# A change to a kernel

A Trainium2 kernel in raw Bass. Each change is traced through the code before it is run; then its result is given, and at the end why.

## The inputs

From the reference program:

~~~python
D_MODEL = 2048
BATCH = 1
SEQ = 512
DEPTH = 1
DEC_BATCH = 8
DEC_SEQ = 1
PAST_LEN = 4096
PAGE_SIZE = 128
EPS = 1e-6
NEG_INF = -1e30
MIX_WIDTH = D_MODEL
A_GROUPS = 4
A_DIM = 128
A_WIDTH = A_GROUPS * A_DIM
CHUNK = 128
B_HEADS = 16
B_KV_HEADS = 2
B_HEAD_DIM = 64
GQA = B_HEADS // B_KV_HEADS
B_WIDTH = B_HEADS * B_HEAD_DIM
B_KV_WIDTH = B_KV_HEADS * B_HEAD_DIM
WINDOW = 128
N_BUCKETS = 32
MAX_DISTANCE = 128
C_HEADS = 4
C_QK_DIM = 64
C_V_DIM = 128
C_QK_WIDTH = C_HEADS * C_QK_DIM
C_WIDTH = C_HEADS * C_V_DIM
MLSTM_CHUNK = 64
IN_SPLITS = (A_WIDTH, A_WIDTH, B_WIDTH, B_KV_WIDTH, B_KV_WIDTH,
             C_QK_WIDTH, C_QK_WIDTH, C_WIDTH, C_WIDTH, C_HEADS, C_HEADS)
IN_WIDTH = sum(IN_SPLITS)
IN_OFFSETS = tuple(int(o) for o in np.cumsum(IN_SPLITS)[:-1])
D_FF = 5632
CONV_W = 3
kernel_name = "hybrid_sgu_swa_mlstm_convffn_step"
~~~

The reference program's inputs, by name, type and shape:

~~~text
x_prompt: float32 [1, 512, 2048]
x_sample: float32 [8, 1, 2048]
cache_swa_k: float32 [1, 8, 128, 2, 64]
cache_swa_v: float32 [1, 8, 128, 2, 64]
state_mlstm_C: float32 [1, 8, 4, 64, 128]
state_mlstm_n: float32 [1, 8, 4, 64]
state_mlstm_m: float32 [1, 8, 4]
state_ffn_conv: float32 [1, 8, 2, 11264]
rel_bias: float32 [32, 16]
norm1: float32 [1, 2048]
w_in: float32 [1, 2048, 3848]
a_v_gain: float32 [1, 512]
a_spatial_w: float32 [1, 4, 128, 128]
a_spatial_b: float32 [1, 4, 128]
b_q_gain: float32 [1, 64]
b_k_gain: float32 [1, 64]
b_sinks: float32 [1, 16]
c_gate_bias: float32 [1, 8]
c_h_gain: float32 [1, 512]
w_out: float32 [1, 2048, 2048]
norm2: float32 [1, 2048]
w_up: float32 [1, 2048, 11264]
ffn_conv_w: float32 [1, 3, 11264]
ffn_conv_b: float32 [1, 11264]
w_down: float32 [1, 5632, 2048]
~~~

## The kernel

This version passes the check below. Parts that the changes do not touch are left out, as marked.

~~~python
from contextlib import ExitStack
import numpy as np
import concourse.bass as bass
from concourse import mybir
F32 = mybir.dt.float32
F32R = mybir.dt.float32r
ACT = mybir.ActivationFunctionType
ALU = mybir.AluOpType
AX_X = mybir.AxisListType.X
P = 128
D = 2048
KC = D // P
T = 512
S = 8
# ... lines 15 to 27 left out
Z_CQ, Z_CK, Z_CV, Z_AV, Z_BK, Z_BV, Z_BQ, Z_CO, Z_AU, Z_N = 0, 2, 4, 8, 12, 13, 14, 22, 26, 30
# ... lines 29 to 41 left out
    at, total = {}, 0
    for name in seq:
        at[name] = total
# ... lines 45 to 70 left out
def hybrid_layer(nc, io):
# ... lines 72 to 74 left out
    class Region:
# ... lines 76 to 79 left out
        def take(self, name, shape, dt=F32):
            size = int(np.prod(shape[1:])) * 4
            size = (size + 31) // 32 * 32
            assert self.at + size <= self.end, (name, self.at + size - self.end)
            t = nc.alloc_sbuf_tensor_at(name, shape, dt, offset=self.at)
            self.at += size
            return t
# ... lines 87 to 128 left out
    zT = z1.take("zT", [P, Z_N, N])
# ... lines 130 to 134 left out
    ps = ctx.enter_context(nc.psum_tensor("ps", [P, 8, 512], F32))
# ... lines 136 to 174 left out
    def unit_dst(u, down):
        if down:
            return raw[:, u, :].rearrange("p (c n) -> p c n", c=GC)
        return raw[:, u, :].rearrange("p (c n) -> p c n", c=KC)
    BANK_A, BANK_B, BANK_C, BANK_D = 4, 0, 6, 2
    BLOCKS = [0, 4, 3, 5, 1, 2, 6]
    BANKS = [[BANK_B, BANK_A, BANK_C, BANK_D, BANK_B, BANK_A, BANK_C], [BANK_D, BANK_A, BANK_C, BANK_B, BANK_D, BANK_A, BANK_C]]
    WEIGHTS = [("a", 0, 0), ("s", 1), ("s", 0), ("s", 2), ("a", 0, 1), ("s", 3), ("a", 1, 1)]
    SUM_MADE = {1: 2, 2: 2, 3: 3, 5: 4}
    E_SLOT = [0, 4, 3, 5]
    def down_bank(m, p, last=False):
        return BANKS[0 if last and m == 3 else m % 2][p]
    def raw_block(slot, r, k):
        return raw[:, slot, :].rearrange("p (s i g r n) -> p s r i g n", s=2, i=2, g=2, r=2)[:, k, r]
    def four(t):
        return t.rearrange("p (i g n) -> p i g n", i=2, g=2)
    def down_weights(p, slot):
        if WEIGHTS[p][0] == "s":
            return four(sums[:, WEIGHTS[p][1], :])
        return raw_block(slot, WEIGHTS[p][1], WEIGHTS[p][2])
    def ring(t, k):
        return t[:, k, :, :].rearrange("p (i g) n -> p i g n", i=2)
    def e_half(t, j):
        return t[:, :, E_SLOT[j], :]
    block = ctx.enter_context(nc.Block())
    r_ssq = Region(keep.at, 2 * N * 4)
    ssq = keep.take("ssq", [P, 2, N])
    rs_end = keep.at
    bbc = r_ssq.again().take("bbc", [P, 4, P])
    v8 = r_ssq.take("v8", [8, 512])
    k8 = r_ssq.take("k8", [8, 256])
    ssum = rs1
    cX = r_x.again()
    gi = cX.take("gi", [4, 8, N])
    cH = Region(gi_start := r_x.start, 6 * N * 4)
    gf = nc.alloc_sbuf_tensor_at("gf", [36, 4, N], F32, offset=gi_start)
    dmat = cH.take("dmat", [P, 1280])
    pmat = cH.take("pmat", [P, 1280])
    tmpm = cH.take("tmpm", [P, T])
    vtok = cX.take("vtok", [P, NB, 4, P + 1])
    kw = cX.take("kw", [P, NB, 4, 64])
    qab = cX.take("qab", [P, T])
    den = cX.take("den", [P, T])
    cout = z1.take("cout", [P, 2, P + 1])
    ct = z1.take("ct", [P, 12, 4])
    rden = z1.take("rden", [P, NB])
    cs = z1.take("cs", [P, 2, 16])
    emts = z1.take("emts", [P, 32])
    kws = z1.take("kws", [P, 2, S])
    ns = z1.take("ns", [P, 2 * S])
    nq = z1.take("nq", [P, 2, S])
    hs = z1.take("hs", [P, 3, 32])
    m0 = z1.take("m0", [4, S])
    gs = z1.take("gs", [4, 2, S])
    dsq = z1.take("dsq", [P, 18, S])
    dvar = z1.take("dvar", [P, 18, S])
    w00 = z1.take("w00", [P, 4])
    asmp = z1.take("asmp", [P, 4, S])
    nX = r_x.again()
    nsq = nX.take("nsq", [P, 4, T])
    head_rows = nX.take("head_rows", [P, 2, T])
    cst = nX.take("cst", [P, 2 * S, P])
    nX = Region(r_x.end - 8704, 8704)
    nsqa = Region(nX.at, 8192).take("nsqa", [P, 4, T])
    vnt = Region(nX.at, 8192).take("vnt", [P, NB, 4, P])
    vm = nX.take("vm", [8, 2, S * P])
    def tiles_of_z(first, count):
        return Region(r_z.start + first * N * 4, count * N * 4)
    nsqb = [tiles_of_z(Z_AU + i, 1).take(f"nsqb{i}", [P, T]) for i in range(2)]
    nvar = [tiles_of_z(Z_AU + 2 + i, 1).take(f"nvar{i}", [P, T]) for i in range(2)]
    vtb = zT[:, Z_BV, 0:T].rearrange("p (j n) -> p j n", j=NB)
# ... lines 246 to 252 stand in the diff
    qb_ = bS.take("qb_", [P, S, 16])
    s_t = bS.take("s_t", [P, P])
    s_s = bS.take("s_s", [P, 129])
    bias_s = bS.take("bias_s", [P, P])
    p_t = bS.take("p_t", [P, P])
    kv8 = bS.take("kv8", [8, 2, P])
    ktb = bS.take("ktb", [P, P])
    sinkbc = z1.take("sinkbc", [P, 16])
    mxn = z1.take("mxn", [P, 4, 2, 4])
    bsink = z1.take("bsink", [P, 1])
    mx8 = z1.take("mx8", [P, 4])
    ax = r_act.again().take("ax", [P, 2, 8, N], F32R)
    r_bx = Region(r_act.start + ACTB // 2, ACTB // 2)
    bx = r_bx.again().take("bx", [P, 2, 8, N], F32R)
    bL = r_bx.again()
    kc_ = tiles_of_z(Z_CK, 2).take("kc_", [P, S, P])
    vc_ = bL.take("vc_", [P, S, P])
    vn8 = Region(rs_end - 2 * N * 4 + 2048, 2048).take("vn8", [8, 512])
    fA = Region(rs_end - 2 * N * 4, r_act.end - rs_end + 2 * N * 4)
    sums = fA.take("sums", [P, 4, 4 * P])
    qacc = fA.take("qacc", [P, 8, NH])
    g_hi = fA.take("g_hi", [P, 2, PIECES, NH], F32R)
    g_lo = fA.take("g_lo", [P, 2, PIECES, NH], F32R)
    zg = fA.take("zg", [P, N + 2])
    za = fA.take("za", [P, N + 2])
    cg = fA.take("cg", [P, N])
    ca = fA.take("ca", [P, N])
    gm0 = fA.take("gm0", [P, N])
    gm1 = fA.take("gm1", [P, N])
    gm2 = fA.take("gm2", [P, N])
    r_tmix = Region(fA.at, 4 * NH * 4)
    tmix = fA.take("tmix", [P, 4, NH])
    gm3 = r_tmix.take("gm3", [P, N])
    ztail = fA.take("ztail", [P, 2 * FC, S + 2])
    cpar = fA.take("cpar", [P, 2, GC, 20])
    par_rows = Region(sel_at, 4 * 4 * P + N * 4).take("par_rows", [20, 2, GC * P])
    fZ = r_z.again()
    ytok = fZ.take("ytok", [P, NB, D])
    ytok8 = fZ.take("ytok8", [S, D])
    TT = 11
    TROWS = (S + 2) * TT
    trow = fZ.take("trow", [TROWS, 2 * FC // TT, P])
    sems = {}
    def s(name):
        if name not in sems:
            sems[name] = sem(name)
        return sems[name]
    bias_in = [sem("bias_in0"), sem("bias_in1")]
    begins = sem("begins")
    slice_mm = sem("slice_mm")
    slice_read = sem("slice_read")
    XB5 = 5
    NORM_QUARTER = 1
    OUT_RAW = 16 * (Z_N // 2)
    RAW_MORE = 48 * (KC // 2)
# ... lines 308 to 313 stand in the diff
    dense_in = {m: d for d, m in enumerate(DENSE)}
    x_early = 11
    EARLY_STORES = 12
    DIAG = [0, 512, 896, 1152]
    SCORE_AT = [(5, 0), (6, 0), (7, 0), (6, 384)]
    USED_IN = 4 + 4 * Z_N
    USED_OUT = 4 + 4 * U_FFN
    class Chain:
        def __init__(self, eng, semaphore):
            self.eng, self.sem, self.n = eng, semaphore, 0
        def __call__(self, ins):
            self.n += 1
            ins.then_inc(self.sem, 1)
            self.eng.wait_ge(self.sem, self.n)
    out_count = [0]
    def store(eng, dst, src):
        out_count[0] += 16
        eng.dma_start(dst, src).then_inc(out_done, 16)
    def begun(eng):
        eng.sem_inc(begins)
    def heads_of(ap, q):
        return ap.rearrange("p (k q b) -> p q k b", q=2, b=S)[:, q]
    LAST_SLICE = 29
    NORMS = 9
    def b_tile(k):
        return (Z_BQ + k - 1, GBQ) if k else (Z_BK, GBK)
    TOKEN_HEADS = 3
    head_of = {SLICE0 + 4 + 2 * h: h for h in range(TOKEN_HEADS)}
    norm_of = {b_tile(k)[0] + 2: k for k in range(NORMS)}
    def square_act(act, k):
        if k == 0:
            act.wait_ge(s("rel_out"), 16)
            act.wait_ge(g_mm, 1)
        act.wait_ge(z_free, b_tile(k)[0] + 3)
        if k >= 2:
            act.wait_ge(s("norm_mm"), k - 1)
        nc.scalar.activation(nsqb[k % 2][:], zT[:, b_tile(k)[0], 0:T], ACT.Square).then_inc(s("norm_sq"), 1)
    def root_act(act, k):
        act.wait_ge(s("norm_var"), k + 1)
        nc.scalar.activation(nvar[k % 2][:], nvar[k % 2][:], ACT.Sqrt).then_inc(s("norm_root"), 1)
    def norm_pe(pe, u):
        k = norm_of[u]
        pe.wait_ge(z_free, u + 2)
        pe.wait_ge(s("norm_sq"), k + 1)
        nc.tensor.matmul(ps[:, 2 * ((u + 1) % 2), :], pairones[:], nsqb[k % 2][:], start=True, stop=True)\
            .then_inc(s("norm_mm"), 1)
    def norm_dve(dve, u, link):
        k = norm_of[u]
        tile, gain = b_tile(k)
        var = nvar[k % 2]
        dve.wait_ge(s("norm_mm"), k + 1)
        if k >= 2:
            dve.wait_ge(s("norm_out"), k - 1)
        nc.vector.tensor_scalar(var[:], ps[:, 2 * ((u + 1) % 2), :], 1.0 / 64, EPS, ALU.mult, ALU.add)\
            .then_inc(s("norm_var"), 1)
        dve.wait_ge(s("norm_root"), k + 1)
        link(nc.vector.reciprocal(var[:], var[:]))
        nc.vector.scalar_tensor_tensor(out=zT[:, tile, 0:T], in0=zT[:, tile, 0:T], scalar=vecs[:, gain:gain + 1],
                                       in1=var[:], op0=ALU.mult, op1=ALU.mult).then_inc(s("norm_out"), 1)
    @block.tensor
    def _(pe):
        def unit_mm(q0, bank, before=None):
            for k in range(4):
                pe.wait_ge(w_lo, q0 + (k + 1))
                if before is not None:
                    before(k)
                tile_mm(k, bank, whi, wlo)
        def tile_mm(k, bank, w_h, w_l, x_h=None, x_l=None):
            x_h, x_l = x_h or act_hi, x_l or act_lo
            for kind, (w, x) in enumerate(((w_h, x_h), (w_h, x_l), (w_l, x_h))):
                for c in range(4):
                    for h in range(2):
# ... lines 386 to 460 left out
        unit_mm(4, 2, before=turn_norm)
# ... lines 462 to 594 left out
                pe.wait_ge(slice_read, g - SLICE0)
            if g < SLICE0 + 2:
                mm = keys_and_values(g)
            elif g < SLICE0 + 10:
                h = (g - SLICE0 - 2) // 2
                mm = outputs(h) if (g - SLICE0) % 2 else scores(h)
            else:
                mm = late(g)
            mm.then_inc(slice_mm, 1)
        slice_pe(SLICE0)
        for u in range(SLICE0 + 1, Z_N):
            pe.wait_ge(z_free, u + 1)
            if u - 1 in norm_of:
                pe.wait_ge(s("norm_var"), norm_of[u - 1] + 1)
            if u - 1 in head_of:
                pe.wait_ge(s("c_head"), head_of[u - 1] + 1)
            def between(k):
                if k == NORM_QUARTER and u in norm_of:
                    norm_pe(pe, u)
                if k == NORM_QUARTER + 1 and u in head_of:
                    turn_head(u, head_of[u])
            unit_mm(4 * u, 2 * (u % 2), before=between)
            slice_pe(u)
        def dense(d):
            u, k = U_OUT + d // 4, d % 4
            late, tile, half = d >= 2 * KC, 2 * (d // 4) + k % 2, k // 2
            if half == 0:
                if tile < 2:
                    pe.wait_ge(z_free, Z_N + 1 + tile)
                elif tile < KC + 2:
                    pe.wait_ge(s("o_half"), tile - 1)
                else:
                    pe.wait_ge(z_free, Z_N + 1 + tile - KC)
            pe.wait_ge(s("b_lo") if late else (s("a_lo") if half else s("c_lo")), 4 + 4 * half if late else 4)
            pe.wait_ge(w_lo, 4 * u + (k + 1))
            half_tile(k, half, bx if late else ax)
        def half_tile(k, half, x):
            b = 2 * (k % 2)
            for kind, (w, p) in enumerate(((whi, 0), (whi, 1), (wlo, 0))):
                for c in range(4):
                    for h in range(2):
                        mm = nc.tensor.matmul(ps[:, b + h, 0:NH], w[:, k, c, :],
                                              x[:, p, 4 * half + c, h * NH:(h + 1) * NH],
                                              start=(half == 0 and kind == 0 and c == 0),
                                              stop=(half == 1 and kind == 2 and c == 3))
            mm.then_inc(w_used, 1)
        def sample(m):
            if m == 2:
                pe.wait_ge(s("a_mix"), 2)
                pe.wait_ge(s("kc_in"), 16 * 2)
                for b in range(S):
                    t = nc.tensor.transpose(ps[:, 4 + b // 4, (b % 4) * P:(b % 4 + 1) * P], kc_[:, b, :], ident[:])
                t.then_inc(s("b_kct"), 1)
            if m == 3:
                pe.wait_ge(slice_read, LAST_SLICE - SLICE0 + 1)
                pe.wait_ge(s("b_kct_read"), 2)
                pe.wait_ge(s("b_q8"), 1)
                for b in range(S):
                    mm = nc.tensor.matmul(ps[:, 6, b * 16:b * 16 + 16], kct[:, b, :], qb_[:, b, :], start=True, stop=True)
                mm.then_inc(s("b_s8"), 1)
            if m == 4:
                pe.wait_ge(s("b_s8_read"), 1)
                nc.tensor.transpose(ps[:, 7, 0:P], s_t[:], ident[:]).then_inc(s("b_s8t"), 1)
            if m == 6:
                pe.wait_ge(s("b_p8"), 1)
                nc.tensor.transpose(ps[:, 7, 0:P], s_s[:, 0:P], ident[:]).then_inc(s("b_p8t"), 1)
            if m == 7:
                pe.wait_ge(s("b_p8t_read"), 1)
                pe.wait_ge(s("vc_in"), 16 * 2)
                for b in range(S):
                    mm = nc.tensor.matmul(ps[:, 7, b * 16:b * 16 + 16], vc_[:, b, :], p_t[:, b * 16:b * 16 + 16],
                                          start=True, stop=True)
# ... lines 667 to 677 stand in the diff
            pe.wait_ge(s("b_prob"), n + 1)
            if n:
                pe.wait_ge(s("b_pt"), n)
            for r in range(2):
                for kb in range(0 if n % 4 else 1, 2):
                    t = nc.tensor.transpose(ps[:, 6, (2 * r + kb) * P:(2 * r + kb + 1) * P],
# ... lines 684 to 704 stand in the diff
        dense(2 * KC + 3)
        with pe.Fori(1, KC // 2) as j:
            for k in range(4):
                if k < 2:
                    pe.wait_ge(z_free, j * 2 + (Z_N + 1 + k))
                pe.wait_ge(w_lo, j * 4 + (4 * U_LATE + k + 1))
                half_tile(k, k // 2, bx)
        def up_mm(q0, bank, before=None):
            for k in range(4):
                pe.wait_ge(w_lo, q0 + (k + 1))
                if before is not None:
                    before(k)
                tile_mm(k, bank, whi, wlo, h2_hi, h2_lo)
        def down_mm(q0, d0):
            for k in range(4):
                pe.wait_ge(w_lo, q0 + (k + 1))
                pe.wait_ge(s("d_add"), d0 + (k + 1))
                b = 4 + 2 * (k % 2)
                for c in range(4):
                    if k == 0 and isinstance(d0, int) and d0 == 0:
                        pe.wait_ge(s("g_lo"), (NG - 1) * 6 + c + 1)
                    for kind, (w, x) in enumerate(((whi, g_hi), (whi, g_lo), (wlo, g_hi))):
                        for h in range(2):
                            mm = nc.tensor.matmul(ps[:, b + h, 0:NH], w[:, k, c, :], x[:, h, E_SLOT[c], :],
                                                  start=(kind == 0 and c == 0), stop=(kind == 2 and c == 3))
                mm.then_inc(w_used, 1)
                yield k
        def down_unit(odd, q, l, ev, read_x, read_y):
            for p in range(PIECES):
                k, bank = p % 4, BANKS[odd][p]
                pe.wait_ge(w_hi, q + (p + 1))
                pe.wait_ge(s("d_ev"), ev + ((4, 6, 7, 7)[p] - PIECES if p < 4 else p - 3))
                if p == 0:
                    pe.wait_ge(z_free, read_x)
                elif p == 3:
                    pe.wait_ge(z_free, read_y)
                for kind, (w, x) in enumerate(((whi, g_hi), (whi, g_lo), (wlo, g_hi))):
                    if kind == 2:
                        pe.wait_ge(w_lo, l + (p + 1))
                    for i in range(2):
                        for g in range(2):
                            mm = nc.tensor.matmul(ps[:, bank + g, 0:NH], w[:, k, 2 * i + g, :], x[:, i, BLOCKS[p], :],
                                                  start=(kind == 0 and i == 0), stop=(kind == 2 and i == 1))
                mm.then_inc(w_used, 1)
        def first_up(k):
            pe.wait_ge(s("h2_lo"), 13 + k)
        def sum_squares():
            pe.wait_ge(s("o_sum"), KC)
            for h in range(2):
                mm = nc.tensor.matmul(ps[:, 4 + h, 0:NH], ones[:], ssum[:, h * NH:(h + 1) * NH], start=True, stop=True)
            mm.then_inc(s("o_sum_mm"), 1)
        def turn_params(grp, d0):
            pe.wait_ge(s("par_in"), grp * 48 + 48)
            if d0 is not None:
                pe.wait_ge(s("d_ev"), d0 + 2)
                begun(pe)
            for c in range(2 * GC):
                t = nc.tensor.transpose(ps[:, 6, 20 * c:20 * c + 20], par_rows[:, c // GC, (c % GC) * P:(c % GC + 1) * P],
                                        ident[0:20, 0:20])
            t.then_inc(s("par_turn"), 1)
        def up_units(q0, use0, j, before=None, params=None):
            for u in range(2):
                pe.wait_ge(z_free, use0 + (2 * j + u + 1))
                up_mm(q0 + 4 * u, 2 * u, before if u == 0 else None)
                if before is not None and u == 0:
                    sum_squares()
                if params is not None and u == (0 if before is None else 1):
                    turn_params(*params)
        up_units(4 * U_FFN, U_FFN, 0, first_up, (0, None))
        for j in range(1, GC):
            up_units(4 * U_FFN + 8 * j, U_FFN, j)
        def up_unit(u, l, read):
# ... lines 777 to 840 left out
    def _(act):
# ... lines 842 to 854 left out
        for row, name in ((40, "b_q_gain"), (41, "b_k_gain")):
# ... lines 856 to 871 left out
        for i, c in enumerate(K_ORDER):
            nc.scalar.activation(act_hi[:, c, :], xT[:, c, :], ACT.Copy, scale=vecs[:, G1 + c:G1 + c + 1]).then_inc(h_hi, 1)
# ... lines 874 to 880 left out
        nc.scalar.activation(brow[:], ps[0:16, 5, P:T], ACT.Copy, scale=8.0).then_inc(s("rel_read"), 1)
# ... lines 882 to 897 left out
        link(nc.scalar.activation(gf[32:36, 2, :], gf[32:36, 1, :], ACT.Exp, scale=-1.0))
# ... lines 899 to 901 left out
        nc.scalar.activation(gi[:, 7, :], gi[:, 4, :], ACT.Exp, scale=-1.0)
# ... lines 903 to 948 left out
        def late(g):
# ... lines 950 to 973 left out
            if g == 26:
                act.wait_ge(s("c_num8_read"), 1)
                act.wait_ge(z_free, Z_BQ + 8 + 2)
# ... lines 977 to 980 left out
        def gate_act(first):
            act.wait_ge(z_free, first + 2 + 2)
            nc.scalar.activation(zT[:, first:first + 2, :], zT[:, first:first + 2, :], ACT.Gelu).then_inc(s("a_gelu"), 1)
        def slice_act(g):
            act.wait_ge(slice_mm, g - SLICE0 + 1)
            if g < SLICE0 + 2:
                yield from values(g)
            elif g < SLICE0 + 10:
                h = (g - SLICE0 - 2) // 2
                yield from (outputs(h) if (g - SLICE0) % 2 else decays(h))
                if g == 20:
                    yield from after_heads()
            else:
                yield from late(g)
        def new_keys():
            nc.scalar.activation(kv8[:], ps[0:S, 6, 128:384].rearrange("p (a n) -> p a n", a=2), ACT.Copy)
            nc.scalar.activation(ktb[:], ps[:, 6, 0:P], ACT.Copy)
            nc.scalar.activation(vn8[:], ps[0:S, 7, :], ACT.Copy).then_inc(s("b_kv"), 1)
        def mix_hi(tile, c, name):
            nc.scalar.activation(ax[:, 0, c, :], zT[:, tile, :], ACT.Copy).then_inc(s(name), 1)
        def out_hi(d):
            u, k = U_OUT + d // 4, d % 4
            q_hi(4 * u + k, k, u % 2, OUT_RAW + 64 * ((u - U_OUT) // 2 + 1))
        for g in range(SLICE0, LAST_SLICE):
            work = slice_act(g)
            next(work, None)
            for k in range(4):
                u = g + 2
                if u < U_OUT:
                    q_hi(4 * u + k, k, u % 2, 16 * (u // 2) + 16)
                else:
                    out_hi(k)
                next(work, None)
                if k == 1 and g + 1 in norm_of:
                    root_act(act, norm_of[g + 1])
                if k == 2 and g + 2 in norm_of:
                    square_act(act, norm_of[g + 2])
            for _ in work:
                pass
        act.wait_ge(w_used, USED_IN)
        for c in range(4):
            act.wait_ge(s("c_mix"), c + 1)
            mix_hi(Z_CO + c, c, "c_hi")
        gate_act(Z_AU + 2)
        for c in range(4):
            if c == 2:
                out_hi(4)
            act.wait_ge(s("a_mix"), c + 1)
            mix_hi(Z_AU + c, 4 + c, "a_hi")
        def sample(m):
            if m == 2:
                for i in range(2):
                    act.wait_ge(s("b_kct"), 1)
                    nc.scalar.activation(kct[:, 4 * i:4 * i + 4, :], ps[:, 4 + i, :].rearrange("p (j n) -> p j n", j=NB),
                                         ACT.Copy).then_inc(s("b_kct_read"), 1)
            if m == 3:
                act.wait_ge(s("b_s8"), 1)
                nc.scalar.activation(s_t[:], ps[:, 6, 0:P], ACT.Copy).then_inc(s("b_s8_read"), 1)
            if m == 4:
                act.wait_ge(s("b_max8"), 1)
                nc.scalar.activation(s_s[:], s_s[:], ACT.Exp, scale=-1.0, bias=mx8[:, 0:1], accum_out=mx8[:, 2:3])\
                    .then_inc(s("b_exp8"), 1)
            if m == 6:
                act.wait_ge(s("b_p8t"), 1)
                nc.scalar.activation(p_t[:], ps[:, 7, 0:P], ACT.Copy).then_inc(s("b_p8t_read"), 1)
        def exps(n):
            lo = 0 if n % 4 else P
            act.wait_ge(s("b_sc"), n + 1)
            for r in range(2):
                e = nc.scalar.activation(sx[:, n % 4, r, lo:257], sx[:, n % 4, r, lo:257], ACT.Exp, scale=-1.0,
                                         bias=mxn[:, n % 4, r, 0:1], accum_out=mxn[:, n % 4, r, 2:3])
            e.then_inc(s("b_exp"), 1)
# ... lines 1053 to 1065 stand in the diff
            nc.scalar.activation(bx[:, 0, u, :], zT[:, Z_BQ + u, :], ACT.Copy).then_inc(s("b_hi"), 1)
        for m in range(2, ROUNDS + 1):
            if m >= AHEAD + 9 and (m - AHEAD - 9) % 4 == 0:
                late_hi((m - AHEAD - 9) // 4)
            if m - 1 in dense_in:
                out_hi(dense_in[m - 1] + 4)
            sample(m)
            if 0 <= m - AHEAD - 3 < STEPS:
                read_turn(m - AHEAD - 3)
            if 0 <= m - AHEAD < STEPS:
                exps(m - AHEAD)
        def residual(n, u, tile):
            act.wait_ge(z_free, n + (Z_N + 3))
            nc.scalar.activation(ssq[:, u, :], xT[:, tile, :].rearrange("p a n -> p (a n)"), ACT.Square).then_inc(s("o_sq"), 1)
            nc.scalar.activation(h2_hi[:, tile, :].rearrange("p a n -> p (a n)"), xT[:, tile, :].rearrange("p a n -> p (a n)"),
                                 ACT.Copy, scale=gain2[:, u:u + 1]).then_inc(s("h2_hi"), 1)
        out_hi(2 * KC + 6)
        act.wait_ge(out_done, 16 * EARLY_STORES)
        residual(0, 0, slice(0, 1))
        out_hi(2 * KC + 7)
        residual(1, 1, slice(1, 2))
        def next_unit(j, slot, landed):
            for k in range(4):
                q_hi(j * 4 + (4 * U_LATE + 4 + k), k, slot, landed)
                if k >= 2:
                    residual(j * 2 + (k - 2), k - 2, bass.ds(j * 2 + (k - 2), 1))
        with act.Fori(0, KC // 4 - 1) as i:
            for u in range(2):
                next_unit(i * 2 + (u + 1), u, i * 64 + (OUT_RAW + 64 * 6))
        with act.Fori(KC // 2 - 1, KC // 2) as j:
            next_unit(j, 0, OUT_RAW + 64 * (KC // 2) + 16)
        def norm_root(n, j):
            act.wait_ge(s("o_mean"), 1)
            nc.scalar.activation(rs2[:], rs2[:], ACT.Sqrt).then_inc(s("o_root"), 1)
        def start_g(n, j):
            act.wait_ge(s("f_zg"), n + 1)
            if j == 0:
                act.wait_ge(s("par_turn"), n_group + 1)
                nc.scalar.activation(cpar[:].rearrange("p a c n -> p (a c n)"), ps[:, 6, 0:40 * GC], ACT.Copy)\
                    .then_inc(s("par_ready"), 1)
                act.wait_ge(s("par_ready"), n_group + 1)
            nc.scalar.activation(cg[:], zg[:, 2:], ACT.Identity, scale=cpar[:, 0, j, 18:19], bias=cpar[:, 0, j, 19:20])\
                .then_inc(s("f_tg"), 1)
        def start_a(n, j):
            act.wait_ge(s("f_za"), n + 1)
            nc.scalar.activation(ca[:], za[:, 2:], ACT.Identity, scale=cpar[:, 1, j, 18:19], bias=cpar[:, 1, j, 19:20])\
                .then_inc(s("f_ta"), 1)
        def silu(n, j):
            act.wait_ge(s("f_cg"), n + 1)
            nc.scalar.activation(cg[:], cg[:], ACT.Silu).then_inc(s("f_silu"), 1)
        gms = [gm0, gm1, gm2, gm0]
        ems = [gm0, gm1, gm2, gm3]
        def seven_hi(q, p, slot, landed, sums_made):
            if p == 0:
                act.wait_ge(raw_in[slot], landed)
            if p in SUM_MADE:
                act.wait_ge(s("s_made"), sums_made + SUM_MADE[p])
            act.wait_ge(w_used, q + 1)
            nc.scalar.activation(ring(whi, p % 4), down_weights(p, slot), ACT.Copy).then_inc(w_hi, 1)
        def gated_hi(n, j):
            act.wait_ge(s("f_m"), n + 1)
            if j < 2:
                nc.scalar.activation(g_hi[:, j, 0, :], gms[j][:, 0:NH], ACT.Copy).then_inc(s("g_hi"), 1)
            else:
                nc.scalar.activation(g_hi[:, j - 2, 1:3, :], halves(gms[j][:]), ACT.Copy).then_inc(s("g_hi"), 1)
        def mixed_hi(n, i):
            act.wait_ge(s("g_mix"), n + 1)
            nc.scalar.activation(g_hi[:, i, 3:7, :], tmix[:], ACT.Copy).then_inc(s("g_hi"), 1)
        def last_hi(n, j):
            act.wait_ge(s("f_m"), n + 1)
            nc.scalar.activation(e_half(g_hi, j), halves(ems[j][:]), ACT.Copy).then_inc(s("g_hi"), 1)
        def ffn_group_act(q0, pair0, grp, with_down, ends=False):
# ... lines 1138 to 1199 left out
    def _(dve):
# ... lines 1201 to 1208 left out
        def square(i):
            link(nc.vector.tensor_tensor_reduce(out=xtok[:, i, :], in0=xtok[:, i, :], in1=xtok[:, i, :], scale=1.0,
# ... lines 1211 to 1341 left out
        def late(g):
# ... lines 1343 to 1385 left out
            if g == 27:
# ... lines 1387 to 1392 left out
                normed += [(Z_BK, 1, 8, GBK), (Z_BQ, 8, 10, GBQ)]
                for tile, n, at, gain in normed:
                    o = stt(out=zT[:, tile:tile + n, T:N], in0=zT[:, tile:tile + n, T:N], scalar=vecs[:, gain:gain + 1],
                            in1=dvar[:, at:at + n, :], op0=mult, op1=mult)
                link(o)
            if g == 28:
                dve.wait_ge(s("a_in"), 16 * 6)
                for c in range(4):
                    o = ts(asmp[:, c, :], zT[:, Z_AV + c, T:N], w00[:, c:c + 1], bbc[:, c, 0:1], mult, add)
            if g == 29:
                dve.wait_ge(s("a_gelu"), 2)
                tt(zT[:, Z_AU:Z_AU + 4, T:N], zT[:, Z_AU:Z_AU + 4, T:N], asmp[:], mult)
                for c in range(4):
                    tt(zT[:, Z_AU + c, 0:T], ps[:, 4 + c, :], zT[:, Z_AU + c, 0:T], mult).then_inc(s("a_mix"), 1)
        def slice_dve(g):
            dve.wait_ge(slice_mm, g - SLICE0 + 1)
            if g < SLICE0 + 2:
                keys(g - SLICE0)
            elif g < SLICE0 + 10:
                h = (g - SLICE0 - 2) // 2
                (outputs if (g - SLICE0) % 2 else scores)(h)
            else:
                late(g)
            dve.drain().then_inc(slice_read, 1)
            dve.wait_ge(slice_read, g - SLICE0 + 1)
        def mix_lo(tile, c, name):
            tt(ax[:, 1, c, :], zT[:, tile, :], ax[:, 0, c, :].bitcast(F32), sub).then_inc(s(name), 1)
        def low_of_c():
            for c in range(4):
                dve.wait_ge(s("c_hi"), c + 1)
                mix_lo(Z_CO + c, c, "c_lo")
        slice_dve(SLICE0)
        for u in range(SLICE0 + 1, Z_N):
            if u == Z_CO:
                dve.wait_ge(s("rel_out"), 16)
            if u in norm_of:
                norm_dve(dve, u, link)
            if u in head_of:
                dve.wait_ge(s("c_turned"), head_of[u] + 1)
                nc.vector.tensor_copy(zT[:, Z_CV + head_of[u], 0:T], ps[:, 2 * ((u + 1) % 2) + 1, :]).then_inc(s("c_head"), 1)
            dve.wait_ge(w_used, 4 * u + 8)
            tt(halves(zT[:, u, :]), pair(2 * (u % 2)), halves(rs1[:]), mult).then_inc(z_free, 1)
            if u == Z_N - 1:
                low_of_c()
            slice_dve(u)
        for r in range(2):
            o = nc.vector.tensor_copy(kd[64 * r:64 * r + 64, :], zT[64 - 64 * r:128 - 64 * r, Z_BK, 0:T])
        o.then_inc(s("b_kd"), 1)
        link(nc.vector.memset(qb_[:], 0.0))
        for kv in range(2):
            for q in range(2):
                o = nc.vector.tensor_copy(
                    qb_[64 * kv:64 * kv + 64, :, :].rearrange("p b (u q) -> p q u b", q=2)[:, q, 4 * kv:4 * kv + 4, :],
                    zT[64 * q:64 * q + 64, Z_BQ + 4 * kv:Z_BQ + 4 * kv + 4, T:N])
        o.then_inc(s("b_q8"), 1)
        dve.wait_ge(s("b_in"), 64)
        link(ts(sinkbc[:], sinkbc[:], -1.0, None, mult))
        def sample(m):
            if m == 4:
                link(ts(s_s[:, P:P + 1], bsink[:], -1.0, None, mult))
                dve.wait_ge(s("b_s8t"), 1)
                nc.vector.tensor_tensor_reduce(out=s_s[:, 0:P], in0=ps[:, 7, 0:P], in1=bias_s[:], scale=-0.125,
                                               scalar=s_s[:, P:P + 1], op0=add, op1=ALU.min, accum_out=mx8[:, 0:1])                    .then_inc(s("b_max8"), 1)
            if m == 5:
                dve.wait_ge(s("b_exp8"), 1)
                link(nc.vector.reciprocal(mx8[:, 3:4], mx8[:, 2:3]))
                ts(s_s[:, 0:P], s_s[:, 0:P], mx8[:, 3:4], None, mult).then_inc(s("b_p8"), 1)
            if m == 7:
                dve.wait_ge(s("b_o8"), 1)
                for kv in range(2):
                    for q in range(2):
                        o = nc.vector.tensor_copy(
                            zT[64 * q:64 * q + 64, Z_BQ + 4 * kv:Z_BQ + 4 * kv + 4, T:N],
                            ps[64 * kv:64 * kv + 64, 7, 0:P].rearrange("p (b u q) -> p q u b", q=2, u=8)[:, q, 4 * kv:4 * kv + 4, :])
# ... lines 1467 to 1481 stand in the diff
            b, lo = n % 4, 0 if n % 4 else P
            dve.wait_ge(s("b_exp"), n + 1)
            link(nc.vector.reciprocal(mxn[:, b, :, 3], mxn[:, b, :, 2]))
            for r in range(2):
                o = ts(sx[:, b, r, lo:256], sx[:, b, r, lo:256], mxn[:, b, r, 3:4], None, mult)
# ... lines 1487 to 1494 stand in the diff
                dve.wait_ge(spilled, 32)
            if tile == x_early:
                dve.wait_ge(spilled, 48)
            dve.wait_ge(w_used, 4 * U_OUT + d + 5)
            x = halves(xT[:, tile, :])
            tt(x, pair(2 * (tile % 2)), x, add).then_inc(s("o_half"), 1)
        def late_lo(u):
            dve.wait_ge(s("b_hi"), u + 1)
# ... lines 1503 to 1510 stand in the diff
                scale(m - AHEAD - 1)
            if m >= AHEAD + 9 and (m - AHEAD - 9) % 4 == 0:
                late_lo((m - AHEAD - 9) // 4)
            d = dense_in.get(m - 1)
            if d is not None and d % 4 >= 2 and d < 2 * KC:
                add_half(d)
        link(nc.vector.memset(ssum[:], 0.0))
        def one(ap):
            return ap.rearrange("p a n -> p (a n)")
        def residual(i, u):
            n = i * 2 + u
            tile = bass.ds(n, 1)
            begun(dve)
            nc.vector.tensor_copy(gain2[:, u:u + 1], vecs[:, bass.ds(n + G2, 1)])
            dve.wait_ge(w_used, i * 4 + (4 * U_LATE + 7 + u))
            x2 = xT[:, tile, :].rearrange("p a (h n) -> p (a h) n", h=2)
            tt(x2, pair(2 * u), x2, add).then_inc(z_free, 1)
            dve.wait_ge(z_free, n + (Z_N + 3))
            dve.wait_ge(s("o_sq"), n + 1)
            tt(ssum[:], ssum[:], ssq[:, u, :], add).then_inc(s("o_sum"), 1)
            dve.wait_ge(s("h2_hi"), n + 1)
            stt(out=one(h2_lo[:, tile, :]), in0=one(xT[:, tile, :]), scalar=gain2[:, u:u + 1],
                in1=one(h2_hi[:, tile, :]).bitcast(F32), op0=mult, op1=sub).then_inc(s("h2_lo"), 1)
            dve.wait_ge(s("h2_lo"), n + 1)
        dve.wait_ge(out_done, 16 * EARLY_STORES)
        with dve.Fori(0, KC // 2) as i:
            for u in range(2):
                residual(i, u)
        dve.wait_ge(w_used, USED_OUT)
        link(nc.vector.memset(zg[:, 0:2], 0.0))
        link(nc.vector.memset(za[:, 0:2], 0.0))
        dve.wait_ge(s("o_sum_mm"), 1)
        ts(halves(rs2[:]), pair(4), 1.0 / D, EPS, mult, add).then_inc(s("o_mean"), 1)
        dve.nop().then_inc(s("d_add"), 2)
        dve.wait_ge(s("o_root"), 1)
        link(nc.vector.reciprocal(rs2[:], rs2[:]))
        gms = [gm0, gm1, gm2, gm0]
        ems = [gm0, gm1, gm2, gm3]
        def down_tiles(m, r, h):
            return xT[:, 4 * m:4 * m + 4, :].rearrange("p (g r) (h n) -> p g r h n", r=2, h=2)[:, :, r, h, :]
        def take_product(q, ev, m, p, last):
            dve.wait_ge(w_used, q + (p + 5))
            if p not in (0, 2):
                dve.wait_ge(s("d_ev"), ev + p)
            bank = down_bank(m, p, last)
            src = pair(bank)
            both = ps[:, bank:bank + 2, 0:NH].rearrange("p g (a n) -> p g a n", a=1).broadcast_to([P, 2, 2, NH])
            tiles = xT[:, 4 * m:4 * m + 4, :].rearrange("p (g r) (h n) -> p g r h n", r=2, h=2)
            acc = qacc[:, 2 * m:2 * m + 2, :]
            if p == 0:
                tt(acc, src, acc, add)
                ins = tt(tiles[:, :, 0, 0, :], src, tiles[:, :, 0, 0, :], add)
            elif p == 1:
                ins = tt(acc, src, acc, add)
            elif p == 2:
                ins = tt(tiles[:, :, :, 1, :], both, tiles[:, :, :, 1, :], add)
            elif p == 3:
                ins = tt(tiles[:, :, 1, :, :], both, tiles[:, :, 1, :, :], add)
            else:
                r, h = ((0, 0), (0, 1), (1, 0))[p - 4]
                ins = tt(tiles[:, :, r, h, :], src, tiles[:, :, r, h, :], add)
            ins.then_inc(s("d_ev"), 1)
        def weight_sums(made, m, slot, landed):
            a11, a12, a21, a22 = (raw_block(slot, r, k) for r in range(2) for k in range(2))
            s1, s2, s3, s4 = (four(sums[:, x, :]) for x in range(4))
            dve.wait_ge(raw_in[slot], landed)
            for i, (to, x, y, op) in enumerate(((s1, a21, a22, add), (s2, s1, a11, sub), (s3, a11, a21, sub), (s4, a12, s2, sub))):
                if i in (1, 3):
                    dve.wait_ge(s("s_made"), made + (4 * m + i))
                tt(to, x, y, op).then_inc(s("s_made"), 1)
        def ffn_group_dve(q0, pair0, grp, base, tail, with_down, ends=False):
# ... lines 1582 to 1627 left out
            def lo(n, j):
# ... lines 1629 to 1654 left out
            def split_of(j):
                lo(n0 + j, j)
# ... lines 1657 to 1711 left out
        with dve.Fori(1, NG - 1) as i:
            steps = ffn_group_dve(i * Q_GRP + Q_FFN, i * 96 + (8 * (U_FFN + U_GRP - 12 + 2) + RAW_MORE), i, i * steps0,
                                  lambda half, j: i * GC + (FC * half + j), True)
            assert steps == steps0
# ... lines 1716 to 1800 left out
        for at, name in enumerate(SEQ_LAST):
            (down_split if name[0] == "d" else up_split)(Q_LAST + QL_AT[name], at % 2)
    @block.sync
    def _(sp):
# ... lines 1805 to 1833 left out
        for a, b, col, unit in ((2, 4, COL_C, Z_CQ), (4, 6, COL_AV, Z_AV), (6, 7, COL_BK, Z_BK),
                                (7, 11, COL_BQ, Z_BQ), (11, 13, COL_C + 8 * P, Z_CO), (13, 15, COL_AU, Z_AU)):
# ... lines 1836 to 1857 left out
        def bias_tile(u):
            for a in range(P // BR):
                sp.dma_start(bst[BR * a:BR * a + BR, u % 2, :, :],
# ... lines 1861 to 1890 left out
        assert out_count[0] == 16 * EARLY_STORES
        for v in range(2, KC // 2):
            load_out(v % 2, 2 * P * v, False, 4 * (U_OUT + v) - 4)
            sp.wait_ge(s("b_sc"), 4 * v - 4)
# ... lines 1895 to 1934 left out
        for row in range(S + 2):
# ... lines 1936 to 1967 left out
    for n, shape in _OUTS:
# ... lines 1969 to 1972 left out
~~~

## The check

Each version is built for the chip and then run in the instruction-level simulator with its race detector on. The run must end, and the outputs must be finite and agree with the reference within bounds. A version can fail by a data race, a semaphore race, a deadlock, NaN or inf, wrong values, a read of memory that it has not written, or a refusal by the build. The simulator fills memory that was never written with NaN and refuses most reads of bytes that still belong to an earlier tile.

## Change 1, to the kernel above

~~~diff
--- before.py
+++ after.py
@@ -246,7 +246,7 @@
     bias_row = tiles_of_z(1, 1).take("bias_row", [P, T])
     kd = tiles_of_z(0, 1).take("kd", [P, T])
     bst = tiles_of_z(4, 2).take("bst", [P, 2, 2, 256])
-    pt = tiles_of_z(6, 2).take("pt", [P, 2, 512])
+    pts = [tiles_of_z(6, 2).take("pt0", [P, 2, 512]), tiles_of_z(2, 2).take("pt1", [P, 2, 512])]
     sx = tiles_of_z(Z_CO, 4).take("sx", [P, 4, 2, 257])
     bS = tiles_of_z(Z_AV, 4)
     kct = bS.take("kct", [P, S, P])
@@ -308,6 +308,7 @@
     U_LATE = U_OUT + KC // 2
     STEPS, AHEAD = 32, 3
     ROUNDS = STEPS + AHEAD + 5
+    assert STEPS % 4 == 0 and AHEAD % 2 == 1
     FREE_ROUNDS = (5, 8, 12, 18, 25, 32)
     DENSE = [m for m in range(ROUNDS) if m not in FREE_ROUNDS]
     assert len(DENSE) == 2 * KC + 2
@@ -667,11 +668,11 @@
                 mm.then_inc(s("b_o8"), 1)
         def qk(n):
             u, i = n // 4, n % 4
-            lo = 0 if i else P
-            pe.wait_ge(s("b_sc") if n else s("b_kd"), n or 1)
+            lo, at = (0 if i else P), 256 * (n % 2)
+            pe.wait_ge(*((s("b_sc"), n - n % 2) if n >= 2 else (s("b_kd"), 1)))
             for r in range(2):
                 keys = zT[64 * r:64 * r + 64, Z_BK, 0:T] if u // 4 == r else kd[64 * r:64 * r + 64, :]
-                mm = nc.tensor.matmul(ps[:, 4 + r, lo:256], zT[64 * r:64 * r + 64, Z_BQ + u, i * P:(i + 1) * P],
+                mm = nc.tensor.matmul(ps[:, 4 + r, at + lo:at + 256], zT[64 * r:64 * r + 64, Z_BQ + u, i * P:(i + 1) * P],
                                       keys[:, (i - 1) * P + lo:(i + 1) * P], start=True, stop=True)
             mm.then_inc(s("b_qk"), 1)
         def turn(n):
@@ -684,21 +685,24 @@
                                             sx[:, n % 4, r, kb * P:(kb + 1) * P], ident[:])
             t.then_inc(s("b_turn"), 1)
         def pv(n):
-            kv, i = n // 16, n % 4
+            kv, i, at = n // 16, n % 4, P * (n % 2)
             pe.wait_ge(s("b_pt"), n + 1)
-            pe.wait_ge(s("b_of") if n else s("b_o8_read"), n or 1)
+            pe.wait_ge(*((s("b_of"), n // 2) if n >= 2 else (s("b_o8_read"), 1)))
             for r in range(2):
                 for kb in range(0 if i else 1, 2):
-                    mm = nc.tensor.matmul(ps[64 * r:64 * r + 64, 7, 0:P],
+                    mm = nc.tensor.matmul(ps[64 * r:64 * r + 64, 7, at:at + P],
                                           vtb[:, i - 1 + kb, 64 * kv:64 * kv + 64],
-                                          pt[:, n % 2, (2 * r + kb) * P:(2 * r + kb + 1) * P],
+                                          pts[n // 2 % 2][:, n % 2, (2 * r + kb) * P:(2 * r + kb + 1) * P],
                                           start=(kb == 0 or i == 0), stop=(kb == 1))
             mm.then_inc(s("b_o"), 1)
         for m in range(ROUNDS):
             sample(m)
-            for part, at in ((pv, AHEAD + 5), (turn, AHEAD + 3), (qk, AHEAD)):
-                if 0 <= m - at < STEPS:
-                    part(m - at)
+            if 0 <= m - AHEAD - 3 < STEPS:
+                turn(m - AHEAD - 3)
+            if m % 2:
+                for part, n in ((pv, m - AHEAD - 6), (pv, m - AHEAD - 5), (qk, m - AHEAD), (qk, m - AHEAD + 1)):
+                    if 0 <= n < STEPS:
+                        part(n)
             if m in dense_in:
                 dense(dense_in[m])
         dense(2 * KC + 2)
@@ -1053,13 +1057,13 @@
         def read_turn(n):
             lo = 0 if n % 4 else P
             act.wait_ge(s("b_turn"), n + 1)
-            if n >= 2:
-                act.wait_ge(s("b_o"), n - 1)
-            nc.scalar.activation(pt[:, n % 2, :].rearrange("p (r k) -> p r k", r=2)[:, :, lo:256],
+            if n >= 4:
+                act.wait_ge(s("b_o"), n - 3)
+            nc.scalar.activation(pts[n // 2 % 2][:, n % 2, :].rearrange("p (r k) -> p r k", r=2)[:, :, lo:256],
                                  ps[:, 6, :].rearrange("p (r k) -> p r k", r=2)[:, :, lo:256], ACT.Copy)\
                 .then_inc(s("b_pt"), 1)
         def late_hi(u):
-            act.wait_ge(s("b_of"), 4 * u + 4)
+            act.wait_ge(s("b_of"), 2 * u + 2)
             if u == 0:
                 act.wait_ge(s("b_o8_read"), 1)
                 act.wait_ge(s("chunk_out"), 16)
@@ -1467,15 +1471,16 @@
                 o.then_inc(s("b_o8_read"), 1)
         def score(n):
             u, b, lo = n // 4, n % 4, 0 if n % 4 else P
+            at = 256 * (n % 2)
             if n % 4 == 0:
                 dve.wait_ge(bias_in[u % 2], 64 * (u // 2 + 1))
             if n >= 4:
                 dve.wait_ge(s("b_turn"), n - 3)
             nc.vector.tensor_copy(sx[:, b, :, 256], sinkbc[:, 2 * u:2 * u + 2])
-            dve.wait_ge(s("b_qk"), n + 1)
+            dve.wait_ge(s("b_qk"), n + 2 - n % 2)
             for r in range(2):
                 o = nc.vector.tensor_tensor_reduce(
-                    out=sx[:, b, r, lo:256], in0=ps[:, 4 + r, lo:256], in1=bst[:, u % 2, r, lo:256], scale=-0.125,
+                    out=sx[:, b, r, lo:256], in0=ps[:, 4 + r, at + lo:at + 256], in1=bst[:, u % 2, r, lo:256], scale=-0.125,
                     scalar=sinkbc[:, 2 * u + r:2 * u + r + 1], op0=add, op1=ALU.min, accum_out=mxn[:, b, r, 0:1])
             o.then_inc(s("b_sc"), 1)
         def scale(n):
@@ -1487,8 +1492,8 @@
             o.then_inc(s("b_prob"), 1)
         def read_o(n):
             u, i = n // 4, n % 4
-            dve.wait_ge(s("b_o"), n + 1)
-            nc.vector.tensor_copy(zT[:, Z_BQ + u, i * P:(i + 1) * P], ps[:, 7, 0:P]).then_inc(s("b_of"), 1)
+            dve.wait_ge(s("b_o"), n + 2)
+            nc.vector.tensor_copy(zT[:, Z_BQ + u, i * P:(i + 2) * P], ps[:, 7, 0:2 * P]).then_inc(s("b_of"), 1)
         def add_half(d):
             tile = 2 * (d // 4) + d % 4 - 2
             if tile == 0:
@@ -1503,8 +1508,8 @@
             tt(bx[:, 1, u, :], zT[:, Z_BQ + u, :], bx[:, 0, u, :].bitcast(F32), sub).then_inc(s("b_lo"), 1)
         for m in range(ROUNDS + 1):
             sample(m)
-            if 0 <= m - AHEAD - 5 < STEPS:
-                read_o(m - AHEAD - 5)
+            if m % 2 and 0 <= m - AHEAD - 6 < STEPS:
+                read_o(m - AHEAD - 6)
             if 0 <= m - AHEAD < STEPS:
                 score(m - AHEAD)
             if 0 <= m - AHEAD - 1 < STEPS:
~~~

### Trace

1. The diff, hunk by hunk.
   - `pt` becomes `pts`: pt0 on z tiles 6-7, pt1 on z tiles 2-3.
   - An assert on STEPS and AHEAD is added.
   - `qk` alternates between halves of banks 4 and 5 and waits on b_sc per pair.
   - `pv` alternates between columns 0:128 and 128:256 of bank 7, reads `pts`, and waits on b_of per pair.
   - The PE round loop keeps `turn` every round and does pv and qk pairs on odd rounds.
   - `read_turn` writes `pts` and waits `b_o >= n-3`.
   - `late_hi` waits `b_of >= 2u+2`.
   - `score` reads at `at` and waits `b_qk >= n+2-n%2`.
   - `read_o` copies 256 columns after `b_o >= n+2`.
   - The DVE round loop calls `read_o(m-9)` on odd rounds only.

2. Space and shape of pt1. `[P, 2, 512]` fp32 is 4096 bytes per partition. Two z tiles are 2·520·4 = 4160 bytes, taking N = T + S = 520 as `zT[..., T:N]` and S = 8 imply. It fits, and no region grows. The assert reads 32 % 4 == 0 and 3 % 2 == 1, so it holds.

3. Who else owns z tiles 2-3? Z_CK = 2, and `kc_ = tiles_of_z(Z_CK, 2)` lies on exactly the same bytes. Does `kc_` still live when pt1 is first written? PE reads it in `sample(2)` after `kc_in >= 32`, and the last transpose carries `t.then_inc(s("b_kct"), 1)`. ACT in its own `sample(2)` does `act.wait_ge(s("b_kct"), 1)`. The first pt1 write is `read_turn(2)` in ACT round 8, after that wait. The two loads and the transposes are therefore ordered before the write. Any other reader of `kc_` or of tiles 2-3 would sit in left-out lines; no printed one exists at that time. Of the neighbours, kd is tile 0, bias_row 1, bst 4-5 and pt0 6-7, all disjoint.

4. Contents of `pts`. Step n uses `pts[n//2%2][:, n%2]`, so there are four slots: n = 0,1 in pt0, 2,3 in pt1, 4,5 in pt0 again. Slots with n % 4 == 0 get only columns lo = 128:256 of each r, and `pv` at i = 0 reads only kb = 1, columns 128:256 and 384:512. The other slots are written in full. No unwritten byte is read. Reuse: `read_turn(4)` overwrites step 0 and waits `b_o >= 1`, which is pv(0). For n = 31 it waits b_o >= 28, so pv(27) is done. This closes.

5. Coverage of the PE loop, ROUNDS = 40. At m = 3: qk0, qk1. At m = 5: qk2, qk3. At m = 9: turn3, pv0, pv1, qk6, qk7. At m = 33: qk30, qk31. At m = 39: pv30, pv31. At m = 1 and 7 all out-of-range indices are skipped. Turns run at m = 6..37. Each step appears once and in rising order, so b_qk and b_o count as their readers expect.

6. Banks 4 and 5. Could PE write while DVE reads the other half? That would be a collision in one bank and quadrant. `score(0)` waits b_qk >= 2 and `score(1)` also waits 2, so both matmul pairs have finished. `qk(2)` and `qk(3)` wait b_sc >= 2, after both scores. For the middle pair 14,15, scores wait 16 and qk(16) waits b_sc >= 16. The banks never have both engines at once. Earlier owners: ACT reads kct from banks 4-5, and `sample(3)` on PE waits `b_kct_read >= 2` just before qk(0). DVE's a_mix reads are covered by `a_mix` and `slice_read`. The second half ends at column 512, exactly one bank.

7. Accumulation bits. A start in qk(1) clears the whole bank's bits, but qk(0) is a single-matmul group already written; the Trainium skill's PSUM page says that only bits are cleared, not data. In `pv`, pv(1)'s start clears bank 7 bits in r's quadrants after pv(0)'s kb = 0,1 pair has been issued. PE matmuls complete in program order, so no open group is hit, and pv(0)'s data stays in columns 0:128. The r halves are in different quadrants.

8. Bank 7 hand-off. pv(0) and pv(1) wait `b_o8_read >= 1`, after DVE read the sample result. `read_o(0)` waits b_o >= 2 and copies both halves. pv(2) and pv(3) wait b_of >= 1, which is that copy; pv(30) waits 15, and read_o(28) is the fifteenth. `read_o` starts at even n, so i is 0 or 2 and `(i+2)*P` is at most 512: one tile u. The 256 output columns map to steps n and n+1 in order.

9. Overwriting the queries. `read_o(n)` overwrites query columns used by qk(n) and qk(n+1). pv(n+1) is issued after those matmuls on PE and completes after them, and b_o >= n+2 orders the copy. Closed.

10. Deadlock. At odd m, PE runs turn(m-6), which needs scale(m-6) from DVE round m-2 and read_turn(m-7) from ACT round m-1. pv(m-8) needs b_pt >= m-7, which is ACT round m-2. pv needs read_o(m-11) from DVE round m-2. qk(m-3) needs b_sc >= m-3, whose last score, m-4, is DVE round m-1. All are earlier rounds.
    DVE at round m needs PE's pv and qk of the same round, which come before that round's `dense`. For odd n, `score` needs a qk from the previous round. ACT `read_turn(m-6)` needs turn(m-6) of PE round m and b_o >= m-9: pv(m-10), PE round m-1 or m-2.

11. The tail and `late_hi`. `late_hi(u)` runs at ACT round 12+4u and needs read_o(4u+2), which is DVE round 4u+11. For u = 7 that is round 39 against 40, with b_of = 16. Before the change read_o(4u+3) was also at round 4u+11, so timing relative to `dense` stays the same. Dense 32 and 33 at m = 38, 39 need b_lo >= 4, from DVE round 24. No cycle.

12. Other readers of the changed counts. `b_of` now ends at 16 instead of 32. Every printed waiter was rescaled: pv and late_hi. SP's printed wait is on b_sc, which still increments once per step. SP lines left out might hold another wait, and the printed lines do not show one.

13. sx and mxn keep their four slots and the `b_turn >= n-3` wait; turn(n-4) is PE round n+2, one before score(n) at round n+3. New operands stay legal: one PSUM input per DVE instruction, fp32, same partitions.

14. Weighing: no fault is found in the printed lines. The riskiest new access is ACT's write of pt1 over `kc_`, closed by `act.wait_ge(s("b_kct"), 1)` in `sample(2)`. The remaining doubt is an unseen use of z tiles 2-3 or of b_of. The forecast is a pass.

Verdict before the run: it passes the check (chance of passing: 86 in 100).

### Result

The version passed the check. It also gave the right result on a Trainium2 chip.

## Why change 1 passed

A near version failed with a data race:

~~~text
PsumBankConflict: PSUM bank conflict (core 0): DVE READ(ps) and the earlier PE WRITE(ps) both use PSUM bank 4, partitions 0-31, and nothing orders them: the earlier instruction is PE instruction #3351 and engine DVE is only synchronized with PE instructions through #3350.
Prior Instruction I-3009 :  PE Matmult wait:S[b_kd]>=1 out=[dt.float32@ps_set+2304:[[4096, 128], [1, 256]]] in=[dt.float32@zT_79_set+6240:[[15600, 64], [1, 256]], dt.float32@zT_79_set+7408:[[15600, 64], [1, 128]]] start_tensor_calc=True stop_tensor_calc=True tile_size=(64, 128) tile_position=(0, 0) 
[cut]
~~~

From that version to this one:

~~~diff
--- before.py
+++ after.py
@@ -670,5 +670,5 @@
             u, i = n // 4, n % 4
             lo, at = (0 if i else P), 256 * (n % 2)
-            pe.wait_ge(*((s("b_sc"), n - 1) if n >= 2 else (s("b_kd"), 1)))
+            pe.wait_ge(*((s("b_sc"), n - n % 2) if n >= 2 else (s("b_kd"), 1)))
             for r in range(2):
                 keys = zT[64 * r:64 * r + 64, Z_BK, 0:T] if u // 4 == r else kd[64 * r:64 * r + 64, :]
@@ -1478,5 +1478,5 @@
                 dve.wait_ge(s("b_turn"), n - 3)
             nc.vector.tensor_copy(sx[:, b, :, 256], sinkbc[:, 2 * u:2 * u + 2])
-            dve.wait_ge(s("b_qk"), n + 1)
+            dve.wait_ge(s("b_qk"), n + 2 - n % 2)
             for r in range(2):
                 o = nc.vector.tensor_tensor_reduce(
~~~

Two consecutive steps now share score banks 4 and 5, in columns 0:256 and 256:512. The Trainium skill's PSUM page makes safety a matter of bank and quadrant, not address, so disjoint columns do not help. The deciding rule comes from that page and from the message.

In this version `b_qk >= n + 2 - n % 2` makes `score(0)` and `score(1)` both wait for 2, so both `qk` steps of the pair have finished. `n - n % 2` makes `qk(2)` and `qk(3)` wait for `b_sc >= 2`, so both scores have finished. The odd-round loop issues `qk` in those pairs.

The near version's `b_qk >= n + 1` lets `score(0)` start after `qk(0)` alone. The message names a write at element 2304 = 4·512 + 256, with `wait:S[b_kd]>=1`: bank 4, second half, hence `qk(1)` with r = 0, #3351. DVE is synchronized only through #3350. The reader is likely `score(0)`, since its instruction is cut.

The other differing line, `n - 1`, would let `qk(2)` start after one score while `score(1)` may still read; not run separately. The kernel before the change alternated `b_sc >= n` with `b_qk >= n + 1`, so one step at a time held the banks.

The trace in hindsight. Step 6 decided it: it asked whether PE could write one half while DVE reads the other, and closed that with scores 0 and 1 waiting for 2 and `qk(2)` waiting for `b_sc >= 2`. The near run confirms that this was the real risk, although step 14 ranked another access as riskiest. Step 7 is false in one detail: `pv(0)` has i = 0, so `range(0 if i else 1, 2)` issues only kb = 1 for each r, as step 4 says, and not a kb = 0,1 pair; its conclusion stands, because that single matmul starts and stops its own group. Step 12 left open an unseen wait on `b_of`, and step 14 an unseen use of z tiles; the simulator's pass shows no such trouble there, and the chip run gave the right result.

To carry over. When two steps are packed into the halves of one PSUM bank, in the same quadrants, and the second write does not wait for the first read, check that the reader waits for both writes of the pair and that the next pair's first write waits for both reads, because the bank and quadrant, not the columns, must be ordered.
